# A change to a kernel

A Trainium2 kernel in raw Bass. Each change is traced through the code before it is run; then its result is given, and at the end why.

## The inputs

From the reference program:

~~~python
D_MODEL = 1024
BATCH = 1
SEQ = 1024
DEPTH = 2
GRID_W = 64
CTX_LEN = 256
BRANCH = 256
MIX_WIDTH = 4 * BRANCH
CONV_K = 3
ATT_HEADS = 4
ATT_KV_HEADS = 2
HEAD_DIM = 64
ROPE_THETA = 10000.0
Q_BLOCK = 128
HG_HEADS = 4
HG_DK = BRANCH // HG_HEADS
HG_DV = BRANCH // HG_HEADS
HG_CHUNK = 64
FN_GROUPS = 4
FN_DIM = BRANCH // FN_GROUPS
EPS = 1e-6
IN_SPLITS = (256, 256, 256, 256,
             256, 128, 128, 256,
             256, 256, 256, 256, 256,
             256, 256)
IN_COLS = 3584
DEPTH_2 = 1
N_ATTN_HEADS = 16
QK_NOPE_DIM = 64
QK_ROPE_DIM = 32
V_HEAD_DIM = 64
Q_LORA_RANK = 384
KV_LORA_RANK = 256
ATTN_SCALE = (QK_NOPE_DIM + QK_ROPE_DIM) ** -0.5
N_SSD_HEADS = 16
SSD_HEAD_DIM = 64
SSD_GROUPS = 2
HEADS_PER_GROUP = N_SSD_HEADS // SSD_GROUPS
SSD_STATE = 128
SSD_CONV = 5
SSD_CHUNK = 128
D_INNER = N_SSD_HEADS * SSD_HEAD_DIM
GN = SSD_GROUPS * SSD_STATE
XBC_WIDTH = D_INNER + 2 * GN
ATTN_WIDTH = N_ATTN_HEADS * V_HEAD_DIM
D_FF = 2816
FFN_CONV = 3
def setup_inputs(seed=0):
    out = dict(first_inputs(seed))
    for name, value in second_inputs(seed + 1).items():
        if name != "x":
            out[name + "_2"] = value
    return out
def setup_inputs(seed=0):
    import zlib
    import numpy as np
    out = dict(_drawn_inputs(seed))
    spreads = {}
    factors = {'ctx': 8.0,
     'c_ctx': 6.066,
     'q_norm_g': 8.0,
     'k_norm_g': 8.0,
     'hgrn_lb': 5.538,
     'hgrn_norm_g': 3.657,
     'ctx_2': 3.024,
     'q_norm_2': 8.0,
     'ssd_conv_b_2': 5.704,
     'ssd_d_2': 7.409,
     'ffn_conv_b_2': 8.0}
    for name, (base, spread) in spreads.items():
        noise = np.random.default_rng([zlib.crc32(name.encode()), seed]).standard_normal(out[name].shape)
        drawn = base * np.exp(spread * noise) if base else spread * noise
        out[name] = __import__('jax').numpy.asarray(drawn.astype(out[name].dtype))
    for name, factor in factors.items():
        out[name] = (out[name] * factor).astype(out[name].dtype)
    return out
~~~

## The kernel

This version passes the check below. Parts that the changes do not touch are left out, as marked.

~~~python
import numpy as np
import concourse.bass as bass
import concourse.mybir as mybir
from contextlib import ExitStack
from concourse.alu_op_type import AluOpType as ALU
ACT = mybir.ActivationFunctionType
AX = mybir.AxisListType
F32 = mybir.dt.float32
U32 = mybir.dt.uint32
F32R = mybir.dt.float32r
P = 128
D = 1024
KD = D // P
CTX, LAT = 256, 1024
T = CTX + LAT
NT, CT_, = T // P, CTX // P
BR = 256
EPS = 1e-6
HD = 64
HALF = 512
ALL_BLOCKS = [(0, CTX), (CTX, HALF), (CTX + HALF, HALF)]
LAT_BLOCKS = ALL_BLOCKS[1:]
# ... lines 23 to 37 left out
A_A = A_W + W_SLOTS * W_BYTES
A_B = A_A + NT * D * 4
A_R = A_B + NT * D * 4
A_C = A_R + 77 * 1024
# ... lines 42 to 49 left out
    def sems(self, *names):
        self.n += 1
        return [self.nc.alloc_semaphore(f"{n}_{self.n}") for n in names]
    def done(self, sems):
        self.nc.clear_and_free_semaphores(list(sems))
        self.nc.all_engine_barrier(sem_only=True)
class Layout:
    def __init__(self, k, offset, end):
        self.k, self.o, self.end = k, offset, end
    def __call__(self, name, shape, dt=F32):
        size = int(np.prod(shape[1:])) * 4
        size = (size + 31) // 32 * 32
        assert self.o + size <= self.end, (name, self.o + size - self.end)
        t = self.k.at(name, shape, self.o, dt)
        self.o += size
        return t
class WeightStream:
    def __init__(self, k, chunks, limit, then):
        self.k, self.chunks, self.limit, self.then = k, chunks, limit, then
        self.ring = [k.at(f"w{i}", [P, KD * HALF], A_W + i * W_BYTES) for i in range(W_SLOTS)]
        self.landed = [k.nc.alloc_semaphore(f"weights_landed{i}") for i in range(W_SLOTS)]
        self.products = k.nc.alloc_semaphore("products")
        self.count = 0
        self.end = {}
        self.loaded = 0
        self.taken = 0
    def take(self, n):
        first = self.taken
# ... lines 78 to 81 left out
        _, kt, cols = self.chunks[c]
# ... lines 83 to 98 left out
        src = self.chunks[c][0]
# ... lines 100 to 170 left out
        self.first, self.n_moves = KD, n_moves
# ... lines 172 to 191 left out
    def bank(self, m):
        return self.k.ps[:, 6 + m % 2, :]
# ... lines 194 to 224 left out
        def link(ins):
            ins.then_inc(self.chain, 1)
            n[0] += 1
            dve.wait_ge(self.chain, n[0])
# ... lines 229 to 283 left out
def project_split(k, jobs, *rooms, moves=(), beside=None, banks=8):
    nc, ws, ps = k.nc, k.ws, k.ps
    NX, NW = 2, 3
# ... lines 287 to 343 left out
    def landed(engine, n, upto=99):
# ... lines 345 to 406 left out
                dve.tensor_tensor(xl[i % NX][:, 0:s["tn"]], x_of(s), xh[i % NX][:, 0:s["tn"]].bitcast(F32),
                                  ALU.subtract).then_inc(x_low, 1)
# ... lines 409 to 443 left out
def modulate_normalize(k, tiles, xt, gain):
    nc, ws, ps, d = k.nc, k.ws, k.ps, k.d
    mods, nt = k.mods, len(tiles)
    lay, rows = Layout(k, A_R, A_C), Layout(k, A_B, A_R)
# ... lines 448 to 458 left out
    def bank(n, half):
        return 4 + 2 * (n % 2) + half
    with nc.Block() as block:
        @block.sync
        def _(sp):
            for i, name in enumerate(("c", "c_ctx", "c_2", "c_ctx_2")):
                src = d[name] if len(d[name].shape) == 1 else d[name][0]
# ... lines 466 to 472 left out
        def _(dve):
            def scale(n):
# ... lines 475 to 493 left out
            turned = ps[:, 2, 0:4 * KD].rearrange("p (j q s) -> p j q s", j=2, q=KD)
# ... lines 495 to 559 left out
    k.done(sems + x_in + mods.sems)
class Heads(Beside):
    NH, NQ, HALVES = 6, 4, ((0, 5), (5, 10))
    def __init__(self, k, layer, qkv, qt, kt, v, lay, first):
        self.k, self.layer, self.qkv, self.qt, self.kt, self.v, self.first = k, layer, qkv, qt, kt, v, first
        NH = self.NH
# ... lines 566 to 571 left out
        (self.tables_in, self.chain, self.squared, self.summed, self.mean_done, self.rooted, self.rotated, self.transposed,
         self.out, self.values) = self.sems = k.sems(
# ... lines 574 to 579 left out
    def load(self, sp):
        d, NH = self.k.d, self.NH
        for h in range(NH):
            g = d["q_norm_g"] if h < self.NQ else d["k_norm_g"]
            sp.dma_start(self.gains[:, h, :], g[self.layer:self.layer + 1, :].to_broadcast([P, HD])).then_inc(self.tables_in, 16)
        for t, n in ((self.cos, 0), (self.sin, 1)):
# ... lines 586 to 592 stand in the diff
        stat = self.stat
        for s in range(self.steps):
            for t in self.reduce_at.get(s + 1, ()):
# ... lines 596 to 598 left out
                if t >= 2:
                    act.wait_ge(self.summed, t - 1)
                act.activation(self.sq[t % 2][:, :, :], self.heads(t), ACT.Square).then_inc(self.squared, 1)
# ... lines 602 to 612 stand in the diff
                act.wait_ge(self.mean_done, half + 1)
                act.activation(stat[:, a:b, :], stat[:, a:b, :], ACT.Sqrt).then_inc(self.rooted, 1)
            if s - 2 in self.tile_at:
                t = self.tile_at[s - 2]
                act.wait_ge(self.transposed, t + 1)
                act.copy(self.qt[0:HD, :, t * P:(t + 1) * P],
                         self.k.ps[0:HD, 6, :].rearrange("p (h c) -> p h c", h=self.NQ))
                act.copy(self.kt[0:HD, :, t * P:(t + 1) * P],
                         self.k.ps[0:HD, 7, 0:2 * P].rearrange("p (h c) -> p h c", h=2)).then_inc(self.out, 1)
            yield
    def dve(self, dve, landed):
        n = [0]
        NH, stat = self.NH, self.stat
        def link(ins):
            ins.then_inc(self.chain, 1)
            n[0] += 1
            dve.wait_ge(self.chain, n[0])
# ... lines 630 to 633 left out
        def part(t, p):
# ... lines 635 to 648 left out
            if p == 2:
                link(dve.tensor_tensor(self.t2[:, :, :], x2, c, ALU.mult))
                link(dve.tensor_tensor(x1, o1, self.t1[:, :, :], ALU.subtract))
                dve.tensor_tensor(x2, o2, self.t2[:, :, :], ALU.add).then_inc(self.rotated, 1)
# ... lines 653 to 660 stand in the diff
                if t in (4, 9):
                    a, b = self.HALVES[t // 5]
                    dve.wait_ge(self.summed, t + 1)
                    dve.tensor_scalar(stat[:, a:b, :], stat[:, a:b, :], 1.0 / HD, EPS, ALU.mult, ALU.add
                                      ).then_inc(self.mean_done, 1)
            if s - 1 in self.root_at:
                half = self.root_at[s - 1]
                a, b = self.HALVES[half]
                dve.wait_ge(self.tables_in, 16 * (NH + 2))
# ... lines 670 to 697 left out
def recurrence(k, qk, a, v, o, sums, outputs, lay, mods=None):
    nc, ps, d = k.nc, k.ps, k.d
# ... lines 700 to 703 left out
    first = want.index(True)
# ... lines 705 to 714 left out
    with nc.Block() as block:
# ... lines 716 to 721 left out
        def _(pool):
            def subtract(r, u, g):
# ... lines 724 to 884 left out
        def _(pe):
# ... lines 886 to 918 left out
            def outputs_of(r, u):
# ... lines 920 to 926 left out
                for h in range(4):
                    c, out = h // 2, ps[:, 6 + h % 2, h // 2 * HD:(h // 2 + 1) * HD]
                    pe.matmul(out, r.sc[:, h % 2, c, :], v[:, t, h * HD:(h + 1) * HD], start=(c == 0), stop=False,
                              skip_group_check=True)
# ... lines 931 to 963 left out
def recurrence_norm(k, layer, o, stat, yt, t_from, lay, moves):
    nc, ps, d = k.nc, k.ps, k.d
    gain = lay("gain", [P, 2])
    moved, gain_in, mean_done, rooted, inverted, scaled, transposed, evacuated = sems = k.sems(
# ... lines 968 to 1010 left out
    k.done(sems)
def mixer_layer(k, layer, XT, YT):
# ... lines 1013 to 1019 left out
    def fm(cols, dst, do, toks, ct0=0):
        return dict(mode="fm", x=x, kt=KD, cols=cols, toks=toks, do=do,
                    dst=lambda s, n: dst(s + ct0)[:, toks[n][0]:toks[n][0] + toks[n][1]])
    def tm(cols, dst, do, toks):
        return dict(mode="tm", x=x, kt=KD, cols=cols, toks=toks, do=do, dst=dst)
# ... lines 1025 to 1031 stand in the diff
    rows = [k.at(f"qkv{i}", [P, NT // 2, HALF], yt + 4 * i * T * 4) for i in range(2)]
    def qkv(t, end=None):
        r = rows[t // 5]
        return r[:, t % 5, :] if end is None else r[:, t % 5:t % 5 + end - t, :]
    heads = Heads(k, layer, qkv, qt, kt, v, spare(), KD + 1)
    project_split(k, [tm(HALF, lambda s, n: qkv(n), "copy", all_tiles),
                      fm(BR, lambda c: YT[:, 2 + c, :], "silu", ALL_BLOCKS),
                      dict(fm(HALF, lambda s: gate[:, s % 2, :], "copy", ALL_BLOCKS), second="times_silu",
# ... lines 1040 to 1055 stand in the diff
    done_rows = d["branches"].rearrange("(c p) t -> p c t", p=P)
    project_split(k, [dict(fm(HALF, lambda s: fu[:, s, :] if s < 2 else YT[:, 4 + s, :], "copy", ALL_BLOCKS), silu_from=2)],
                  Layout(k, lay.o, A_C), moves=[(done_rows[:, 2:4, :], YT[:, 2:4, :])], beside=conv)
    lay = Layout(k, A_R + 2 * T * 4, A_C)
    fourier(k, fu, YT, ctx_out, lay, [(done_rows[:, 0:2, :], YT[:, 0:2, :])])
    lay = Layout(k, A_R, A_C)
    a = [lay(f"a{i}", [P, 2, T]) for i in range(2)]
# ... lines 1063 to 1071 left out
                      tm(BR, lambda s, n: v[:, n, :], "copy", all_tiles)],
                  Layout(k, A_B, A_B + 4 * T * 4), Layout(k, lay.o, A_C), beside=gates)
    lay = Layout(k, rest, A_C)
# ... lines 1075 to 1080 left out
def latents_prepare(k, raw, cqT, ckvT, krT, dt, lay, lay2, tables):
    nc, ps, d = k.nc, k.ps, k.d
# ... lines 1083 to 1088 left out
    (in_, squared, mean_done, rooted, chain, scaled, transposed, out_act, out_dve) = sems = k.sems(
# ... lines 1090 to 1123 left out
            def link(ins):
                ins.then_inc(chain, 1)
                n[0] += 1
                dve.wait_ge(chain, n[0])
# ... lines 1128 to 1188 left out
    nc, ps, d = k.nc, k.ps, k.d
# ... lines 1190 to 1194 left out
    ready, copied, swapped, turned, first_half, second_half = sems = k.sems(
        "products_ready", "plain_copied", "swapped", "turned", "first_half", "second_half")
# ... lines 1197 to 1250 left out
        self.sems = k.sems("pair_weights_in0", "pair_weights_in1", "pair_products", "pair_out", "rope_placed",
                           "rows_zeroed", "rows_set", "values_high", "values_low")
# ... lines 1253 to 1255 left out
        self.pv_done, self.q_high, self.q_low, self.k_high, self.k_low = pv_done, q_high, q_low, k_high, k_low
# ... lines 1257 to 1265 left out
        ps, ckvT, cqT = self.k.ps, self.ckvT, self.cqT
# ... lines 1267 to 1287 left out
        ps, Q, Kt, vh = self.k.ps, self.Q, self.Kt, self.V[p % 2][0]
# ... lines 1289 to 1317 left out
        t0 = 4 * (g - 5)
# ... lines 1319 to 1362 left out
        for high, low in V:
# ... lines 1364 to 1370 left out
        self.k, self.dt, self.w_end, self.tot, self.eac, self.acT, self.first = k, dt, w_end, tot, eac, acT, 1
# ... lines 1372 to 1374 left out
        self.ones = lay("ones", [P, P])
        self.ac_high = lay("ac_high", [P, LAT // P, 4, 8], F32R)
        self.split = lay("ac_parts", [P, LAT // P, 4, 4, 8])
# ... lines 1378 to 1382 left out
        for dst, src in ((self.bias, d["ssd_dt_bias_2"]), (self.alog, d["ssd_a_log_2"])):
# ... lines 1384 to 1392 left out
        def link(ins):
            ins.then_inc(self.chain, 1)
            n[0] += 1
            dve.wait_ge(self.chain, n[0])
# ... lines 1397 to 1427 left out
        for half in range(2):
# ... lines 1429 to 1448 left out
        ps = self.k.ps
# ... lines 1450 to 1469 left out
def ssd_scan(k, xs, bt, ct, btm, dt, acT, tri, w_end, tot, eac, y, skip, lay, lay2, room):
    nc, ps, d = k.nc, k.ps, k.d
    NLT = LAT // P
# ... lines 1473 to 1475 left out
    U = NT
    xw = [[room(f"xw{w}{i}", [P, D]) for i in range(2)] for w in range(2)]
    S = [[room(f"s{w}{i}", [P, D]) for i in range(2)] for w in range(2)]
# ... lines 1479 to 1486 left out
     placed, z_ready, exped, w_ready, diag_done, y_out) = sems = k.sems(
# ... lines 1488 to 1661 left out
            def add(t, g, what, done=off_added):
                yt = y[:, t, half(g)]
                if (t, g) in y_at:
                    dve.wait_ge(*y_at[t, g])
                else:
                    first = min(t, NLT - 1 - t)
                    dve.wait_ge(skipped, 4 * first + (2 if t >= NLT // 2 else 0) + g + 1)
                dve.tensor_tensor(yt, what, yt, ALU.add).then_inc(done, 1)
                count[done] += 1
                y_at[t, g] = (done, count[done])
# ... lines 1672 to 1749 left out
def ffn_up(k, XT, G, rooms):
    nc, ps, d, ws = k.nc, k.ps, k.d, k.ws
    NX, NW, NB = 3, 2, LAT // HALF
# ... lines 1753 to 1767 left out
        ws.end[c] = base + PER * (i + 1)
# ... lines 1769 to 1903 left out
    nc, ps, d, ws = k.nc, k.ps, k.d, k.ws
# ... lines 1905 to 1910 left out
    even, odd = lay("even", [P, 2, M]), lay("odd", [P, 2, M])
    both = [[lay(f"sum{i}", [P, 257]), lay(f"difference{i}", [P, 257])] for i in range(2)]
    (tab_in, moved, folded, channels, mid_ready, z_act, z_dve, chain, gated) = sems = k.sems(
        "tables_in", "moved", "folded", "channels", "middle_ready", "z_by_act", "z_by_dve", "dve_chain", "gated")
# ... lines 1915 to 1922 left out
        ws.end[chunk_ctx] = ws.count
# ... lines 1924 to 1928 left out
        ws.end[chunk_lat[b]] = ws.count
    lat = fu[:, :, CTX:T]
    def z_of(n):
        kind, t = items[n]
# ... lines 1933 to 2002 left out
            def link(ins):
                ins.then_inc(chain, 1)
                n[0] += 1
                dve.wait_ge(chain, n[0])
# ... lines 2007 to 2042 left out
    def begin(self, first, last, bank, lay, col=0):
        k, ws = self.k, self.k.ws
        self.first, self.last, self.bank, self.col = first, last, bank, slice(col, col + P)
# ... lines 2046 to 2055 left out
        d, row = self.k.d, i * HALF
        which = 0 if row < 3 * D else 1 if row < M2 else 2
        off = row - (0, 3 * D, M2)[which]
        src = (d["b_mod"][0:1, :], d["b_mod"][1:2, :], d["b_mod_2"][0:1, :])[which]
# ... lines 2060 to 2065 left out
        k, ws, c, j = self.k, self.k.ws, self.chunks[i], i - self.first
        bank = self.bank(j)
# ... lines 2068 to 2081 left out
        k, ws, c, j = self.k, self.k.ws, self.chunks[i], i - self.first
# ... lines 2083 to 2095 left out
class Rooms:
    def __init__(self, *rooms):
        self.rooms = rooms
    def __call__(self, name, shape, dt=F32):
        size = (int(np.prod(shape[1:])) * 4 + 31) // 32 * 32
        room = next(r for r in self.rooms if r.o + size <= r.end)
        return room(name, shape, dt)
# ... lines 2103 to 2106 left out
        self.k, self.y, self.turned, self.gain, self.attn = k, y, turned, gain, attn
# ... lines 2108 to 2116 left out
        self.sems = self.sems + self.z_in
# ... lines 2118 to 2212 left out
def project_normalize(k, y, kt, tiles, sizes, xt, mod_cols, gain, lay, gates, post=None, pre=None, stored=None, beside=None):
    nc, ps, d, ws = k.nc, k.ps, k.d, k.ws
# ... lines 2215 to 2242 left out
    S = len(steps)
# ... lines 2244 to 2258 left out
    sems = k.sems("rows_in", "cols_in", "squared", "rooted", "dve_chain", "scaled", "transposed", "evac_act", "evac_dve",
                  "gate_ready", "x_high", "x_low", "w_high", "w_low", "drained_act", "drained_dve", "gated", "squares_spent")
# ... lines 2261 to 2263 left out
    sems = sems + x_in
    if stored is None:
        stored = k.sems(*[f"sum_stored{i}" for i in range(NS)])
        sems = sems + stored
# ... lines 2268 to 2277 left out
        who, count = drained_of[n]
# ... lines 2279 to 2287 left out
        for kind, j in order:
# ... lines 2289 to 2302 left out
    before = [list(range(nf))] + groups
# ... lines 2304 to 2315 left out
            def link(ins):
                ins.then_inc(chain, 1)
                chained[0] += 1
                dve.wait_ge(chain, chained[0])
                return chained[0]
# ... lines 2321 to 2367 left out
            def add(n):
                w, x = tiles[n], xs[n % NS]
                dve.wait_ge(x_in[n % NS], 16 * (n // NS + 1))
                if w["res"]:
                    if post is not None:
                        dve.wait_ge(gated, n - nf + 1)
                    else:
                        wait_drained(dve, n)
                    step_ready[n, "sum"] = link(dve.tensor_tensor(x[:, :], tmp[(n - nf) % NB][:, :], x[:, :], ALU.add))
                    store_ready[n] = chained[0]
# ... lines 2378 to 2436 left out
                dve.tensor_tensor(xl[i % NX][:, 0:s["tn"]], y(s["kk"], s["t0"], s["tn"]),
                                  xh[i % NX][:, 0:s["tn"]].bitcast(F32), ALU.subtract).then_inc(x_low, 1)
# ... lines 2439 to 2608 left out
                sp.dma_start(xs[n % NS][:, :], tiles[n]["src"]).then_inc(x_in[n % NS], 16)
# ... lines 2610 to 2634 left out
        self.k, self.LB, self.a, self.key, self.first = k, layer > 0, a, key, first
        self.e = [lay(f"e{i}", [P, T]) for i in range(2)]
        self.ones = lay("ones", [P, 1])
        self.lbp = lay("lbp", [P, 2, 4])
        self.g = lay("g", [P, 8, 4])
        self.lb_in, self.dve_chain, self.bounds, self.magnitude, self.shifted, self.act_chain = self.sems = k.sems(
            "bounds_in", "gates_dve_chain", "bounds_ready", "magnitude", "shifted", "gates_act_chain")
# ... lines 2642 to 2651 left out
        def link(ins, sem=self.dve_chain):
            ins.then_inc(sem, 1)
            counts[sem] = counts.get(sem, 0) + 1
            dve.wait_ge(sem, counts[sem])
# ... lines 2656 to 2705 left out
        count = [0]
        def link(ins):
            ins.then_inc(self.act_chain, 1)
            count[0] += 1
            act.wait_ge(self.act_chain, count[0])
# ... lines 2711 to 2756 left out
        self.S = [lay(f"s{n}{i}", [P, 2, HD]) for i in range(2)]
# ... lines 2758 to 2760 left out
        self.bank, self.keys_bank = 2 * direction, 4 + direction
# ... lines 2762 to 2772 left out
        first = self.qk[:, self.direction, self.order[u], :, :]
# ... lines 2774 to 2777 left out
def latent_attention(k, units, lay, scale, pairs):
    nc, ps = k.nc, k.ps
    NPT, NPR, LAG = 2, 4, 3
    kh = [lay(f"k_high{i}", [P, T], F32R) for i in range(2)]
    kl = [lay(f"k_low{i}", [P, T], F32R) for i in range(2)]
    qh = [lay(f"q_high{i}", [P, HALF], F32R) for i in range(2)]
    ql = [lay(f"q_low{i}", [P, HALF], F32R) for i in range(2)]
    prh = [lay(f"probs_high{i}", [P, HALF], F32R) for i in range(NPR)]
    prl = [lay(f"probs_low{i}", [P, HALF], F32R) for i in range(NPR)]
    mx = [lay(f"mx{i}", [P, 4]) for i in range(2)]
    rec = lay("rec", [P, HALF])
    pt = [pairs.krT[:, i * HALF:(i + 1) * HALF] for i in range(NPT)]
# ... lines 2790 to 2793 left out
    U, KEYS = len(units), T // P
    NQ = HALF // P
# ... lines 2796 to 2803 left out
    with nc.Block() as block:
# ... lines 2805 to 2810 left out
            def keys_low(kid, piece):
                w = units[2 * kid]
                a, b = w["rows_max"]
                s = slice(piece * (T // 2), (piece + 1) * (T // 2))
                if piece == 0:
                    pool.wait_ge(k_high, kid + 1)
                    if kid >= 2:
                        pool.wait_ge(st_ready, KEYS * 2 * (kid - 1))
                ins = pool.tensor_tensor(kl[kid % 2][a:b, s], w["k"][a:b, s], kh[kid % 2][a:b, s].bitcast(F32), ALU.subtract)
                ins.then_inc(k_low if piece else k_low_half, 1)
                pool.wait_ge(k_low if piece else k_low_half, kid + 1)
            def queries_low(u):
                w = units[u]
                a, b = w["rows"]
                pool.wait_ge(q_high, u + 1)
                if u >= 2:
                    pool.wait_ge(st_ready, KEYS * (u - 1))
                pool.tensor_tensor(ql[u % 2][a:b, :], w["q"][a:b, :], qh[u % 2][a:b, :].bitcast(F32),
                                   ALU.subtract).then_inc(q_low, 1)
                pool.wait_ge(q_low, u + 1)
# ... lines 2831 to 2856 left out
        def _(pe):
# ... lines 2858 to 2871 left out
            def turn(u):
                r = units[u]["row"]
                pe.wait_ge(maxed, NQ * (u + 1))
                if u >= 1:
                    pe.wait_ge(row_set, u)
                pairs.wait_bank(pe, u)
                for i in range(NQ):
                    mm = pe.matmul(ps[r:r + 1, 3, i * P:(i + 1) * P], mx[u % 2][:, i:i + 1], k.ident[:, :],
                                   start=True, stop=True)
                mm.then_inc(turned, 1)
            def scores(u, i):
                w = units[u]
                r0, r1 = w["rows_max"]
# ... lines 2885 to 2892 left out
                keys = slice(i * P, (i + 1) * P)
                hi, lo = kh[w["kid"] % 2][r0:r1, keys], kl[w["kid"] % 2][r0:r1, keys]
# ... lines 2895 to 2897 left out
            def pv(u, i):
                g = KEYS * u + i
                if i == 0 and u >= 2:
                    pe.wait_ge(normed, u - 1)
                if i == 0:
                    pairs.wait_values(pe, u // 4)
                pe.wait_ge(probs_low, g + 1)
                vh, vl = units[u]["v"](i)
                o = ps[:, 6 + u % 2, :]
                pe.matmul(o, vh, prh[g % NPR][:, :], start=(i == 0), stop=False)
                pe.matmul(o, vl, prh[g % NPR][:, :], start=False, stop=False)
                pe.matmul(o, vh, prl[g % NPR][:, :], start=False, stop=(i == KEYS - 1)).then_inc(pv_done, 1)
# ... lines 2910 to 2973 left out
        def _(dve):
            n = [0]
            pairs.constant_rows(dve)
            def link(ins):
                ins.then_inc(chain, 1)
                n[0] += 1
                dve.wait_ge(chain, n[0])
            def maxima(u, i):
                dve.wait_ge(s_ready, NQ * u + i + 1)
                if i == 0 and u >= 2:
                    dve.wait_ge(turned, u - 1)
                src = ps[:, 0:3, :].rearrange("p a b -> p (a b)")[:, 0:T]
                dve.tensor_reduce(mx[u % 2][:, i:i + 1], src, AX.X, ALU.max).then_inc(maxed, 1)
            def row(u):
                r = units[u]["row"]
                dve.wait_ge(turned, u + 1)
                if u >= 2:
                    dve.wait_ge(st_ready, KEYS * (u - 1))
                dve.wait_ge(q_low, u + 1)
                dve.tensor_scalar(qh[u % 2][r:r + 1, :], ps[r:r + 1, 3, :], -1.0, None, ALU.mult).then_inc(row_high, 1)
                dve.wait_ge(row_high, u + 1)
                dve.scalar_tensor_tensor(ql[u % 2][r:r + 1, :], ps[r:r + 1, 3, :], -1.0,
                                         qh[u % 2][r:r + 1, :].bitcast(F32), ALU.mult, ALU.subtract).then_inc(row_set, 1)
            def normalise(u):
                w = units[u]
                a, b = (64, 0) if w["odd"] else (0, 64)
                bank = 6 + u % 2
                dve.wait_ge(pv_done, KEYS * (u + 1))
                link(dve.reciprocal(rec[a:a + 64, :], ps[b:b + 64, bank, :]))
                dve.tensor_tensor(w["out"], ps[a:a + 64, bank, :], rec[a:a + 64, :], ALU.mult).then_inc(normed, 1)
                dve.wait_ge(normed, u + 1)
            for u in range(U):
                for i in range(NQ):
                    maxima(u, i)
                    if i == 1 and u >= 2:
                        normalise(u - 2)
                row(u)
# ... lines 3011 to 3141 stand in the diff
            def link(ins):
# ... lines 3143 to 3188 stand in the diff
        self.taps = lay("taps", [P, 2, 3])
        self.t = lay("convolved", [P, 2, T])
        self.taps_in, self.chain = self.sems = k.sems("taps_in", "conv_chain")
# ... lines 3192 to 3195 left out
    def dve(self, dve, landed):
        taps, n = self.taps, [0]
        def link(ins):
            ins.then_inc(self.chain, 1)
            n[0] += 1
            dve.wait_ge(self.chain, n[0])
# ... lines 3202 to 3216 left out
def first(k):
# ... lines 3218 to 3224 left out
def build_program(nc, d, out):
    k = K(nc, d, out)
    k.base = (nc.sbuf_base + 31) // 32 * 32
    with ExitStack() as ctx:
# ... lines 3229 to 3233 left out
        scratch = lambda: Layout(k, A_R, A_C)
# ... lines 3235 to 3237 left out
        def rows(name, t):
# ... lines 3239 to 3257 left out
def second_block(k, XA, rows, tile):
# ... lines 3259 to 3279 left out
    Q = [lay(f"q{i}", [P, LAT]) for i in range(2)]
# ... lines 3281 to 3287 left out
    units = []
    for p in range(NH2 // 2):
        for odd in range(2):
            for b in range(2):
                units.append(dict(
                    rows=(0, P) if odd else (0, 96), rows_max=(0, P) if odd else (0, 97), row=32 if odd else 96,
                    odd=odd, nq=HALF, nk=T, q=Q[odd][:, b * HALF:(b + 1) * HALF], k=Kt[odd][:, :], kid=2 * p + odd,
# ... lines 3295 to 3314 left out
    def job(n):
# ... lines 3316 to 3414 left out
~~~

## The check

Each version is built for the chip and then run in the instruction-level simulator with its race detector on. The run must end, and the outputs must be finite and agree with the reference within bounds. A version can fail by a data race, a semaphore race, a deadlock, NaN or inf, wrong values, a read of memory that it has not written, or a refusal by the build. The simulator fills memory that was never written with NaN and refuses most reads of bytes that still belong to an earlier tile.

## Change 1, to the kernel above

~~~diff
--- before.py
+++ after.py
@@ -586,7 +586,7 @@
             sp.dma_start(t[:, :, :], d["rope1"][n].rearrange("(t p) f -> p t f", p=P)).then_inc(self.tables_in, 16)
     def free(self, engine, half):
         engine.wait_ge(self.transposed, self.HALVES[half][1])
-        engine.wait_ge(self.values, 4 * (half + 1))
+        engine.wait_ge(self.values, half + 1)
     def heads(self, t, a=0, b=6):
         return self.qkv(t)[:, a * HD:b * HD].rearrange("p (h e) -> p h e", h=b - a)
     def act(self, act, landed):
@@ -602,11 +602,7 @@
             if s + 1 in self.root_at:
                 half = self.root_at[s + 1]
                 a, b = self.HALVES[half]
-                for g in range(2):
-                    for e in (0, 2):
-                        for t in ((a, b),):
-                            src = self.qkv(a, b)[:, :, (self.NH + g) * HD:(self.NH + g + 1) * HD]
-                            act.copy(self.v[:, a:b, g, e * HD:(e + 1) * HD], src).then_inc(self.values, 1)
+                act.copy(self.v[:, a:b, :], self.qkv(a, b)[:, :, self.NH * HD:(self.NH + 2) * HD]).then_inc(self.values, 1)
             if s in self.root_at:
                 half = self.root_at[s]
                 a, b = self.HALVES[half]
@@ -653,8 +649,6 @@
         for s in range(self.steps):
             if s == 0:
                 dve.memset(self.kt[HD:HD + 1, :, :], 1.0)
-                for g in range(2):
-                    dve.memset(self.v[:, :, g, HD:2 * HD], 1.0)
             for t in self.reduce_at.get(s, ()):
                 dve.wait_ge(self.squared, t + 1)
                 dve.tensor_reduce(stat[:, t, :], self.sq[t % 2][:, :, :], AX.X, ALU.add).then_inc(self.summed, 1)
@@ -1025,7 +1019,7 @@
     lay = Layout(k, A_R, A_C)
     yt = A_A if YT is k.buf[0] else A_B
     qt, kt = lay("qt", [P, 4, T]), lay("kt", [P, 2, T])
-    v = lay("v", [P, NT, 2, 3 * HD])
+    v = lay("v", [P, NT, 2 * HD])
     scratch = lay.o
     spare = lambda: Layout(k, yt + 6 * T * 4, yt + KD * T * 4)
     gate, u = YT[:, 0:2, :], YT[:, 4:6, :]
@@ -1040,16 +1034,12 @@
                            free=lambda engine: heads.free(engine, 0)),
                       dict(fm(HALF, lambda s: u[:, s % 2, :], "copy", ALL_BLOCKS), second="times",
                            free=lambda engine: heads.free(engine, 1))], Layout(k, lay.o, A_C), beside=heads, banks=6)
-    def part(h, t0, tn):
-        g, odd = h // 2, h % 2
-        return dict(odd=odd, v=lambda i: v[:, i, g, odd * HD:odd * HD + P],
-                    out=YT[odd * HD:(odd + 1) * HD, 2 + g, t0:t0 + tn])
-    units = [dict(kid=h // 2, nk=T, q=qt[0:HD, h, t0:t0 + tn], k=kt[:, h // 2, :], parts=[part(h, t0, tn)])
-             for h in range(4) for t0, tn in LAT_BLOCKS]
+    units = [dict(kid=g, nk=T, nq=tn, q=[qt[0:HD, 2 * g + odd, t0:t0 + tn] for odd in range(2)], out=YT[:, 2 + g, t0:t0 + tn])
+             for g in range(2) for t0, tn in LAT_BLOCKS]
     if ctx_out:
-        units += [dict(kid=g, nk=CTX, q=qt[0:HD, 2 * g:2 * g + 2, 0:CTX], k=kt[:, g, :],
-                       parts=[part(2 * g + odd, 0, CTX) for odd in range(2)]) for g in range(2)]
-    branch_attention(k, units, Layout(k, scratch, A_C), spare(), HD ** -0.5)
+        units += [dict(kid=g, nk=CTX, nq=CTX, q=[qt[0:HD, 2 * g + odd, 0:CTX] for odd in range(2)], out=YT[:, 2 + g, 0:CTX])
+                  for g in range(2)]
+    branch_attention(k, units, kt, v, Layout(k, scratch, A_C), spare(), HD ** -0.5)
     lay = Layout(k, A_R, A_C)
     fu = lay("fu", [P, 2, T])
     conv = ConvBranch(k, layer, u, gate, lay)
@@ -3011,131 +3001,211 @@
             for u in range(U - 2, U):
                 normalise(u)
     k.done(sems)
-def branch_attention(k, units, lay, lay2, scale):
+def branch_attention(k, units, kt, v, lay, lay2, scale):
     nc, ps = k.nc, k.ps
-    NPT = 4
-    kh = [lay(f"k_high{i}", [P, T], F32R) for i in range(2)]
-    kl = [lay(f"k_low{i}", [P, T], F32R) for i in range(2)]
-    qh = [lay(f"q_high{i}", [P, HALF], F32R) for i in range(2)]
-    ql = [lay(f"q_low{i}", [P, HALF], F32R) for i in range(2)]
-    pt = [lay2(f"pt{i}", [P, HALF]) for i in range(NPT)]
-    mx = [lay(f"mx{i}", [P, 4]) for i in range(2)]
-    rec = lay2("rec", [P, HALF])
-    (k_high, k_low, q_high, q_low, s_ready, maxed, turned, row_high, row_set, st_ready, exped, pv_done, chain,
-     normed) = sems = k.sems("k_high", "k_low", "q_high", "q_low", "row_scores", "row_maxed", "max_turned",
-                             "max_row_high", "max_row_set", "scores", "probs", "pv", "dve_chain", "normed")
+    NPT, NSB, PART = 6, 3, 2 * P
+    k_all = [lay(f"k_low_high{i}", [P, T], F32R) for i in range(2)]
+    k_one = [lay(f"k_high_one{i}", [P, T], F32R) for i in range(2)]
+    q_two = [[lay(f"q_high_twice{i}{s}", [P, HALF], F32R) for s in range(2)] for i in range(2)]
+    q_row = [[lay(f"q_low_row{i}{s}", [P, HALF], F32R) for s in range(2)] for i in range(2)]
+    mx = [lay(f"mx{i}", [P, 2 * HALF // P], F32R) for i in range(2)]
+    ones = lay("ones", [P, HD])
+    rooms = Rooms(lay2, lay)
+    pt = [kt.rearrange("p g t -> p (g t)")[:, i * HALF:(i + 1) * HALF] for i in range(5)]
+    pt += [rooms(f"pt{i}", [P, HALF])[:, :] for i in range(NPT - len(pt))]
+    acc = [[rooms(f"acc{i}{s}", [P, HALF]) for s in range(2)] for i in range(2)]
+    late = [rooms(f"late{s}", [P, HALF]) for s in range(2)]
+    rec = late[0]
+    (k_high, k_low, k_both, q_high, q_low, set_, s_ready, maxed, st_ready, exped, pv_done, added, late_done,
+     summed, chain, inverted, normed) = sems = k.sems(
+        "k_high", "k_low", "k_both", "q_high", "q_low", "ones_set", "row_scores", "row_maxed",
+        "scores", "probs", "pv", "probs_added", "late_added", "probs_summed", "dve_chain", "sums_inverted", "normed")
+    row_set = [k.sems(*[f"max_row_set{i}{s}" for s in range(2)]) for i in range(2)]
     U = len(units)
-    q0, k0 = [0], [0]
-    for u in units:
-        q0.append(q0[-1] + HALF // P)
-        k0.append(k0[-1] + u["nk"] // P)
-    def piece(tile, a, b, w):
-        t = tile[a:b, :]
-        return t if len(w["parts"]) == 1 else t.rearrange("p (h t) -> p h t", h=len(w["parts"]))
+    steps_of = [w["nk"] // P for w in units]
+    s0, r0 = [0], [0]
+    for w in units:
+        s0.append(s0[-1] + w["nk"] // P)
+        r0.append(r0[-1] + 2 * w["nq"] // P)
+    row_sets = [16 * sum(w["nq"] // P for w in units[u % 2:u + 1:2]) for u in range(U)]
+    STEPS = [(u, i) for u in range(U) for i in range(steps_of[u])]
+    LONG = T // P
+    def tile_no(u, i, s):
+        return 2 * (s0[u] + i) + s
+    def early(u):
+        return steps_of[u] - 2 if steps_of[u] == LONG else steps_of[u]
+    def adds(u):
+        return 2 * (early(u) - 1 + (steps_of[u] == LONG))
+    a0 = [0]
+    for u in range(U):
+        a0.append(a0[-1] + adds(u))
+    def rows_at(u, i):
+        if u + 1 >= U:
+            return []
+        rows = r0[u + 2] - r0[u + 1]
+        if steps_of[u] < LONG:
+            return [2 * i, 2 * i + 1]
+        ends = [0, 1, 2, 4, 5, 6, 8, 8, 8, 8] if rows == 8 else [0, 1, 2, 3, 4, 4, 4, 4, 4, 4]
+        return list(range(ends[i - 1] if i else 0, ends[i]))
+    def row_place(u, r):
+        per = units[u]["nq"] // P
+        return r // per, r % per * P
+    def last_tile(u):
+        return tile_no(u, steps_of[u] - 1, 1)
+    ring, jobs = {}, []
+    for g, (u, i) in enumerate(STEPS):
+        for s in range(2):
+            ring[u, i, s] = len(jobs)
+            jobs.append(("tile", tile_no(u, i, s) + 1))
+        if g % 2 == 0 and g >= 2 and STEPS[g - 2][1] == 0 and STEPS[g - 2][0] >= 1:
+            ring["sum", STEPS[g - 2][0] - 1] = len(jobs)
+            jobs.append(("sum", STEPS[g - 2][0]))
+    for u in (U - 2, U - 1):
+        if ("sum", u) not in ring:
+            ring["sum", u] = len(jobs)
+            jobs.append(("sum", u + 1))
+    def bank(*job):
+        return 3 + ring[job] % NSB
+    def wait_ring(pe, *job):
+        n = ring[job] - NSB
+        if n >= 0:
+            kind, count = jobs[n]
+            pe.wait_ge(exped if kind == "tile" else inverted, count)
     with nc.Block() as block:
         @block.sync
         def _(sp):
-            k.ws.load_until(sp, k.ws.taken)
+            for u, w in enumerate(units):
+                for s in range(2):
+                    per = w["nq"] // P
+                    sp.wait_ge(maxed, r0[u] + (s + 1) * per)
+                    if u >= 2:
+                        sp.wait_ge(st_ready, last_tile(u - 2) + 1)
+                    for j in range(per):
+                        sp.dma_start(q_row[u % 2][s][HD:HD + 1, j * P:(j + 1) * P].bitcast(F32),
+                                     mx[u % 2][:, s * per + j:s * per + j + 1].bitcast(F32)).then_inc(row_set[u % 2][s], 16)
+                if u == 0:
+                    k.ws.load_until(sp, k.ws.taken)
         @block.gpsimd
         def _(pool):
-            split = set()
-            for u, w in enumerate(units):
-                kid = w["kid"]
-                if kid not in split:
-                    split.add(kid)
-                    pool.tensor_copy(kh[kid][0:HD + 1, :], w["k"][0:HD + 1, :]).then_inc(k_high, 1)
-                    pool.wait_ge(k_high, kid + 1)
-                    pool.tensor_tensor(kl[kid][0:HD + 1, :], w["k"][0:HD + 1, :], kh[kid][0:HD + 1, :].bitcast(F32),
-                                       ALU.subtract).then_inc(k_low, 1)
+            n = 0
+            for u in range(U):
                 if u >= 2:
-                    pool.wait_ge(st_ready, k0[u - 1])
-                high, low = piece(qh[u % 2], 0, HD, w), piece(ql[u % 2], 0, HD, w)
-                pool.tensor_copy(high, w["q"]).then_inc(q_high, 1)
-                pool.wait_ge(q_high, u + 1)
-                pool.tensor_tensor(low, w["q"], high.bitcast(F32), ALU.subtract).then_inc(q_low, 1)
+                    pool.wait_ge(summed, u - 1)
+                for i in range(1, early(u)):
+                    for s in range(2):
+                        a, m = acc[u % 2][s][:, 0:units[u]["nq"]], tile_no(u, i, s)
+                        pool.wait_ge(exped, m + 1)
+                        first = a if i > 1 else pt[tile_no(u, 0, s) % NPT][:, 0:units[u]["nq"]]
+                        if i > 1:
+                            pool.wait_ge(added, n - 1)
+                        pool.tensor_tensor(a, first, pt[m % NPT][:, 0:units[u]["nq"]], ALU.add).then_inc(added, 1)
+                        n += 1
+                if steps_of[u] == LONG:
+                    for s in range(2):
+                        pool.wait_ge(late_done, 2 * u + s + 1)
+                        pool.wait_ge(added, n - 1)
+                        pool.tensor_tensor(acc[u % 2][s][:, :], acc[u % 2][s][:, :], late[s][:, :], ALU.add).then_inc(added, 1)
+                        n += 1
         @block.tensor
         def _(pe):
-            def row_scores(u, i):
-                w = units[u]
-                g = q0[u] + i
-                if i == 0:
-                    pe.wait_ge(k_high, w["kid"] + 1)
-                    pe.wait_ge(q_high, u + 1)
+            def row_scores(u, r):
+                w, (s, c) = units[u], row_place(u, r)
+                g = r0[u] + r
+                if r == 0:
+                    pe.wait_ge(k_both, w["kid"] + 1)
+                    pe.wait_ge(k_low, w["kid"] + 1)
+                pe.wait_ge(q_high, 2 * u + s + 1)
                 if g >= 1:
                     pe.wait_ge(maxed, g)
                 for b in range(0, w["nk"], HALF):
                     n = min(HALF, w["nk"] - b)
-                    mm = pe.matmul(ps[:, b // HALF, 0:n], qh[u % 2][0:HD, i * P:(i + 1) * P],
-                                   kh[w["kid"]][0:HD, b:b + n], start=True, stop=True)
+                    mm = pe.matmul(ps[:, b // HALF, 0:n], q_two[u % 2][s][:, c:c + P], k_all[w["kid"]][:, b:b + n],
+                                   start=True, stop=True)
                 mm.then_inc(s_ready, 1)
-            def turn(u):
-                pe.wait_ge(maxed, q0[u + 1])
-                if u >= 1:
-                    pe.wait_ge(row_set, u)
-                for i in range(HALF // P):
-                    mm = pe.matmul(ps[HD:HD + 1, 3, i * P:(i + 1) * P], mx[u % 2][:, i:i + 1], k.ident[:, :],
-                                   start=True, stop=True)
-                mm.then_inc(turned, 1)
-            def scores(u, i):
+            def scores(u, i, s):
                 w = units[u]
-                g = k0[u] + i
                 if i == 0:
-                    pe.wait_ge(k_low, w["kid"] + 1)
-                    pe.wait_ge(q_low, u + 1)
-                    pe.wait_ge(row_set, u + 1)
-                if g >= 2:
-                    pe.wait_ge(exped, g - 1)
-                o = ps[:, 4 + g % 2, :]
+                    pe.wait_ge(q_low, 2 * u + s + 1)
+                    pe.wait_ge(row_set[u % 2][s], row_sets[u])
+                wait_ring(pe, u, i, s)
+                o, nq = ps[:, bank(u, i, s), 0:w["nq"]], w["nq"]
                 keys = slice(i * P, (i + 1) * P)
-                hi, lo = kh[w["kid"]][0:HD + 1, keys], kl[w["kid"]][0:HD + 1, keys]
-                pe.matmul(o, hi, qh[u % 2][0:HD + 1, :], start=True, stop=False)
-                pe.matmul(o, hi, ql[u % 2][0:HD + 1, :], start=False, stop=False)
-                pe.matmul(o, lo, qh[u % 2][0:HD + 1, :], start=False, stop=True).then_inc(st_ready, 1)
+                pe.matmul(o, k_all[w["kid"]][:, keys], q_two[u % 2][s][:, 0:nq], start=True, stop=False)
+                pe.matmul(o, k_one[w["kid"]][0:HD + 1, keys], q_row[u % 2][s][0:HD + 1, 0:nq], start=False, stop=True
+                          ).then_inc(st_ready, 1)
             def pv(u, i):
                 w = units[u]
-                g, n = k0[u] + i, w["nk"] // P
+                pe.wait_ge(exped, tile_no(u, i, 1) + 1)
                 if i == 0 and u >= 2:
                     pe.wait_ge(normed, u - 1)
-                pe.wait_ge(exped, g + 1)
-                m = HALF // len(w["parts"])
-                for j, part in enumerate(w["parts"]):
-                    mm = pe.matmul(ps[:, 6 + u % 2, j * m:(j + 1) * m], part["v"](i), pt[g % NPT][:, j * m:(j + 1) * m],
-                                   start=(i == 0 and j == 0), stop=(i == n - 1), skip_group_check=True)
+                for c in range(0, w["nq"], PART):
+                    for s in range(2):
+                        mm = pe.matmul(ps[s * HD:(s + 1) * HD, 6 + u % 2, c:c + PART], v[:, i, w["kid"] * HD:(w["kid"] + 1) * HD],
+                                       pt[tile_no(u, i, s) % NPT][:, c:c + PART], start=(i == 0 and c == 0),
+                                       stop=(i == steps_of[u] - 1), skip_group_check=True)
                 mm.then_inc(pv_done, 1)
-            len_of = lambda u: units[u]["nk"] // P
-            for i in range(HALF // P):
-                row_scores(0, i)
-            turn(0)
-            for u, w in enumerate(units):
-                n = w["nk"] // P
-                ahead = list(range(HALF // P)) if u + 1 < U else []
-                to_turn = u + 1 < U
-                for i in range(n):
-                    scores(u, i)
-                    if i >= 2:
-                        pv(u, i - 2)
-                    elif u >= 1:
-                        pv(u - 1, len_of(u - 1) - 2 + i)
-                    if ahead and i in (1, 2, 5, 6):
-                        row_scores(u + 1, ahead.pop(0))
-                    elif not ahead and to_turn:
-                        turn(u + 1)
-                        to_turn = False
-                for i in ahead:
-                    row_scores(u + 1, i)
-                if to_turn:
-                    turn(u + 1)
-            for i in range(2):
-                pv(U - 1, len_of(U - 1) - 2 + i)
+            def sums(u):
+                w = units[u]
+                if u == 0:
+                    pe.wait_ge(set_, 1)
+                pe.wait_ge(added, a0[u + 1])
+                wait_ring(pe, "sum", u)
+                for c in range(0, w["nq"], PART):
+                    for s in range(2):
+                        mm = pe.matmul(ps[s * HD:(s + 1) * HD, bank("sum", u), c:c + PART], ones[:, :],
+                                       acc[u % 2][s][:, c:c + PART], start=(c == 0), stop=True, skip_group_check=True)
+                mm.then_inc(summed, 1)
+            for n in range(r0[1]):
+                row_scores(0, n)
+            for g, (u, i) in enumerate(STEPS):
+                for s in range(2):
+                    scores(u, i, s)
+                for n in rows_at(u, i):
+                    row_scores(u + 1, n)
+                if g % 2 == 0 and g >= 2:
+                    for b in (g - 2, g - 1):
+                        pv(*STEPS[b])
+                    if STEPS[g - 2][1] == 0 and STEPS[g - 2][0] >= 1:
+                        sums(STEPS[g - 2][0] - 1)
+            for b in (len(STEPS) - 2, len(STEPS) - 1):
+                pv(*STEPS[b])
+            for u in (U - 2, U - 1):
+                if ring["sum", u] >= ring["sum", U - 1] or steps_of[u] < LONG and u == U - 2:
+                    sums(u)
         @block.scalar
         def _(act):
+            def keys(g):
+                act.copy(k_one[g][0:HD + 1, :], kt[0:HD + 1, g, :]).then_inc(k_high, 1)
+                act.copy(k_all[g][HD:P, :], kt[0:HD, g, :]).then_inc(k_both, 1)
+            def queries(u, s):
+                w = units[u]
+                if u >= 2:
+                    act.wait_ge(st_ready, last_tile(u - 2) + 1)
+                    act.wait_ge(q_low, 2 * (u - 2) + s + 1)
+                act.copy(q_two[u % 2][s][0:HD, 0:w["nq"]], w["q"][s])
+                act.copy(q_two[u % 2][s][HD:P, 0:w["nq"]], w["q"][s]).then_inc(q_high, 1)
+            keys(units[0]["kid"])
+            queries(0, 0)
+            queries(0, 1)
+            keys(1 - units[0]["kid"])
+            act.wait_ge(k_both, 2)
+            act.wait_ge(k_low, 2)
             for u, w in enumerate(units):
-                for i in range(w["nk"] // P):
-                    g = k0[u] + i
-                    act.wait_ge(st_ready, g + 1)
-                    if g >= NPT:
-                        act.wait_ge(pv_done, g - NPT + 1)
-                    act.activation(pt[g % NPT][:, :], ps[:, 4 + g % 2, :], ACT.Exp, scale=scale).then_inc(exped, 1)
+                for i in range(steps_of[u]):
+                    for s in range(2):
+                        m = tile_no(u, i, s)
+                        if u + 1 < U and i == 0:
+                            queries(u + 1, s)
+                        act.wait_ge(st_ready, m + 1)
+                        if m >= NPT:
+                            uu, ii = STEPS[(m - NPT) // 2]
+                            act.wait_ge(pv_done, s0[uu] + ii + 1)
+                            if ii < early(uu):
+                                act.wait_ge(added, a0[uu] + 2 * (max(ii, 1) - 1) + s + 1)
+                            else:
+                                act.wait_ge(late_done, 2 * uu + s + 1)
+                        act.activation(pt[m % NPT][:, 0:w["nq"]], ps[:, bank(u, i, s), 0:w["nq"]], ACT.Exp, scale=scale
+                                       ).then_inc(exped, 1)
         @block.vector
         def _(dve):
             n = [0]
@@ -3143,46 +3213,67 @@
                 ins.then_inc(chain, 1)
                 n[0] += 1
                 dve.wait_ge(chain, n[0])
-            def maxima(u, i):
-                w = units[u]
-                dve.wait_ge(s_ready, q0[u] + i + 1)
-                if i == 0 and u >= 2:
-                    dve.wait_ge(turned, u - 1)
+            def maxima(u, r):
+                w, g = units[u], r0[u] + r
+                dve.wait_ge(s_ready, g + 1)
+                if r == 0 and u >= 2:
+                    for done in row_set[u % 2]:
+                        dve.wait_ge(done, row_sets[u - 2])
                 nb = (w["nk"] + HALF - 1) // HALF
                 src = ps[:, 0:nb, :].rearrange("p a b -> p (a b)")[:, 0:w["nk"]]
-                dve.tensor_reduce(mx[u % 2][:, i:i + 1], src, AX.X, ALU.max).then_inc(maxed, 1)
-            def row(u):
-                dve.wait_ge(turned, u + 1)
+                dve.tensor_reduce(mx[u % 2][:, r:r + 1], src, AX.X, ALU.max, negate=True).then_inc(maxed, 1)
+            def keys_low(g):
+                dve.wait_ge(k_high, g + 1)
+                dve.tensor_tensor(k_all[g][0:HD, :], kt[0:HD, g, :], k_one[g][0:HD, :].bitcast(F32), ALU.subtract
+                                  ).then_inc(k_low, 1)
+            def queries_low(u, s):
+                w = units[u]
+                dve.wait_ge(q_high, 2 * u + s + 1)
                 if u >= 2:
-                    dve.wait_ge(st_ready, k0[u - 1])
-                dve.wait_ge(q_low, u + 1)
-                dve.tensor_scalar(qh[u % 2][HD:HD + 1, :], ps[HD:HD + 1, 3, :], -1.0, None, ALU.mult).then_inc(row_high, 1)
-                dve.wait_ge(row_high, u + 1)
-                dve.scalar_tensor_tensor(ql[u % 2][HD:HD + 1, :], ps[HD:HD + 1, 3, :], -1.0,
-                                         qh[u % 2][HD:HD + 1, :].bitcast(F32), ALU.mult, ALU.subtract).then_inc(row_set, 1)
+                    dve.wait_ge(st_ready, last_tile(u - 2) + 1)
+                dve.tensor_tensor(q_row[u % 2][s][0:HD, 0:w["nq"]], w["q"][s], q_two[u % 2][s][0:HD, 0:w["nq"]].bitcast(F32),
+                                  ALU.subtract).then_inc(q_low, 1)
+            def add_late(u):
+                for s in range(2):
+                    a, b = (tile_no(u, LONG - 2 + j, s) for j in range(2))
+                    dve.wait_ge(exped, b + 1)
+                    if u >= 1:
+                        dve.wait_ge(added, a0[u])
+                    dve.tensor_tensor(late[s][:, :], pt[a % NPT], pt[b % NPT], ALU.add).then_inc(late_done, 1)
             def normalise(u):
                 w = units[u]
-                bank, m = 6 + u % 2, HALF // len(w["parts"])
-                dve.wait_ge(pv_done, k0[u + 1])
-                for j, part in enumerate(w["parts"]):
-                    a, b = (64, 0) if part["odd"] else (0, 64)
-                    c = slice(j * m, (j + 1) * m)
-                    link(dve.reciprocal(rec[a:a + 64, c], ps[b:b + 64, bank, c]))
-                    link(dve.tensor_tensor(rec[a:a + 64, c], rec[a:a + 64, c], part["out"], ALU.mult))
-                    last = dve.tensor_tensor(part["out"], ps[a:a + 64, bank, c], rec[a:a + 64, c], ALU.mult)
-                    if j + 1 < len(w["parts"]):
-                        link(last)
-                last.then_inc(normed, 1)
+                r = rec[:, 0:w["nq"]]
+                dve.wait_ge(summed, u + 1)
+                dve.wait_ge(pv_done, s0[u + 1])
+                dve.reciprocal(r, ps[:, bank("sum", u), 0:w["nq"]]).then_inc(inverted, 1)
+                dve.wait_ge(inverted, u + 1)
+                link(dve.tensor_tensor(r, r, w["out"], ALU.mult))
+                dve.tensor_tensor(w["out"], ps[:, 6 + u % 2, 0:w["nq"]], r, ALU.mult).then_inc(normed, 1)
                 dve.wait_ge(normed, u + 1)
-            for u in range(U):
-                for i in range(HALF // P):
-                    maxima(u, i)
-                    if i == 1 and u >= 2:
-                        normalise(u - 2)
-                row(u)
-            for u in range(max(U - 2, 0), U):
+            dve.memset(ones[:, :], 1.0).then_inc(set_, 1)
+            keys_low(units[0]["kid"])
+            for r in range(r0[1]):
+                maxima(0, r)
+                if r < 2:
+                    queries_low(0, r)
+                if r == 2:
+                    keys_low(1 - units[0]["kid"])
+            normalised = 0
+            for g, (u, i) in enumerate(STEPS):
+                if i == 0 and u >= 1 and steps_of[u - 1] == LONG:
+                    add_late(u - 1)
+                for m in rows_at(u, i):
+                    maxima(u + 1, m)
+                if u + 1 < U and i < 2:
+                    queries_low(u + 1, i)
+                if g % 2 and g >= 3 and STEPS[g - 3][1] == 0 and STEPS[g - 3][0] >= 1:
+                    normalise(STEPS[g - 3][0] - 1)
+                    normalised += 1
+            if steps_of[U - 1] == LONG:
+                add_late(U - 1)
+            for u in range(normalised, U):
                 normalise(u)
-    k.done(sems)
+    k.done(sems + row_set[0] + row_set[1])
 class ConvBranch(Beside):
     def __init__(self, k, layer, u, gate, lay):
         self.k, self.layer, self.u, self.gate, self.first = k, layer, u, gate, 0
~~~

### Trace

1. The diff, hunk by hunk.
   - `free`: the `values` threshold goes from 4*(half+1) to half+1.
   - `Heads.act`: four copies per half into a padded `v` become one copy per half.
   - `Heads.dve`: the memset of ones in `v` goes.
   - `mixer_layer`: `v` becomes [P, NT, 128]; units become pairs of heads.
   - `branch_attention`: new tiles, probabilities stored over `kt`, banks 0-2 row scores, 3-5 a ring, 6-7 PV, the max row moved by DMA, probability sums on GpSimd and the tensor engine.
   - The vector queue is rewritten to match, and `k.done` frees `row_set` too.

2. `values`. The old loop gave 2*2*1 = 4 increments per half, the new copy gives 1, and `free` waits for 1 and 2. Shapes: `qkv(0,5)[:, :, 384:512]` is [P,5,128] and `v[:, 0:5, :]` is [P,5,128]. The only reader of the removed ones was the old PV slice. The new denominator comes from `ones`, set by `dve.memset(ones...)`, and `sums(0)` waits `set_` 1. Lines 596-598 are left out, but the copy keeps its place.

3. Space, in bytes. `scratch` is at 20480 + 10240 + 5120 = 35840 of 78848, so `lay` has 43008. k_all and k_one take 20480, q_two and q_row 16384, mx 64, ones 256: 37184. `spare()` is 2*1280*4 = 10240, five tiles of 2048. Seven are wanted (pt 1, acc 4, late 2), so two fall into `lay`: 41280. It fits by 1728. The flattened `kt` has 2560 columns, exactly five pt tiles.

4. Arithmetic. k_all holds low in 0-63 and high in 64-127; q_two holds q_high twice: together k·q_high. k_one·q_row gives k_high·q_low plus 1 times the negated max. Row 64 of k_one is the `kt` memset of 1.0, copied by `kt[0:HD + 1]`. Row 64 of q_row comes from the DMA. The first PE reader waits `row_set`, `q_low`, and `k_low`, which itself follows `k_high`. All rows are written.

5. Does exp overwrite `kt` too early? ACT waits `k_both` 2 and `k_low` 2 before the first exp. `keys_low(1)` runs after `maxima(0,2)`, and the ACT increments needed to reach it (`k_high`, `k_both`, `q_high`) all come before the first exp, so no exp is needed to reach it. No cycle.

6. Start of the queues. ACT: keys(0), queries(0,0), queries(0,1), keys(1). PE row_scores(0,0) needs k_both 1, k_low 1, q_high 1. DVE: keys_low(0), maxima 0, queries_low(0,0), and so on to 8 maxima. Sync sends four columns at `maxed` 4 and four at 8; each `row_set[0][s]` reaches 64 = row_sets[0].

7. Can `row_set` be met by mixed increments? Unit 2's DMAs on `row_set[0]` start after `st_ready` reaches last_tile(0)+1, hence after the PE's wait for 64. DVE's wait for row_sets[0] comes before maxima(2,0), which those DMAs also need. With context the totals are 64, 128, 160. Each waits for the full total, as the Trainium skill's DMA page requires.

8. Ring by hand, with context: s0 = 0,10,20,30,40,42,44. Jobs are tiles of steps 0 to 12 (indices 0-25), sum 0 at 26, step 13 at 27-28, step 14 at 29-30. Index 29 waits `inverted` 1. DVE at g=13 does maxima(2, 2 and 3), then normalise(0), needing `summed` 1 from g=12 and `pv_done` 10 from the batch at g=10. PE issues row_scores at g=13 before step 14's wait, so the queues meet.

9. Probability tiles. Tile m waits for tile m-6, three steps back. At even g step g-3 was issued in the batch at g-2; at odd g in the batch at g-1. PE never needs a later exp for those. The GpSimd side: tile (uu,0) needs a0+s+1, its add at i=1; tile (uu,3) needs a0+4+s+1, indices 4 and 5. Steps 8 and 9 of a long unit wait `late_done` 2uu+s+1. The counts agree with adds = 2*(8-1+1) = 16.

10. `acc`: add n waits `added` n-1, and the previous add on that accumulator has index n-2, so its completion is covered. That matters because the Trainium skill lists same-engine waits as often required. Unit u waits `summed` u-1 before reusing acc[u%2].

11. `rec = late[0]`: are they in conflict? normalise(0) writes it after `summed` 1, so GpSimd has already consumed late. add_late(1) at g=20 follows normalise(0)'s `normed` wait. add_late(u) also waits `added` a0[u]. Closed.

12. The end. With context, sum 3 falls at g=42, and GpSimd's unit 5 waits `summed` 4, which it satisfies. Step 43's tiles wait for unit 4's add at i=1, independent of sum 3. PE then runs pv 42, 43, sums(4) (waits `inverted` 4, met by DVE at g=43) and sums(5). Without context U=4: sums 0-2 in the loop, the final test skips u=2 and issues 3; DVE normalises 3 at the end. rows_at(4,0) = [0,1] and rows_at(4,1) = [2,3], four rows of a 256-wide unit.

13. PSUM. pv starts only at i=0, c=0 for each half of the partitions. Halves 0-63 and 64-127 are separate quadrants, so the second start does not clear the first's bits, and c=256 overwrites on clear bits: the zero-region rule in the Trainium skill's PSUM page. Bank 6+u%2 is reused after `normed` u-1. Ring banks wait `exped` or `inverted`; banks 0-2 wait `maxed`. GpSimd touches no PSUM, and the final multiply has one PSUM input.

14. Operand rules. The DMA goes from [128,1] to [1,128], both sides F32 through bitcast, partition only in dim 0, 4-byte pieces, far below the descriptor limit. Whether the builder objects to the differing shapes or to a max reduction with `negate=True` into F32R is not shown; the Trainium skill does not say. Reduction by max sums nothing.

15. Weighing: no race, cycle or unwritten read was found. The residual risk is the builder's view of the column-to-row DMA. The riskiest new access is probabilities written over `kt`, closed by `act.wait_ge(k_both, 2)` and `act.wait_ge(k_low, 2)`. The forecast is that it passes.

Verdict before the run: it passes the check (chance of passing: 82 in 100).

### Result

The version passed the check.

## Why change 1 passed

A near version failed with a data race:

~~~text
RaceCondition: Single-core race (core 0)
WRITE(kt_34_705) without proper synchronization with prior op READ(kt_34_705) which is Activation instruction #294, but this WRITE is only synchronized with Activation instructions through #293.
Prior Instruction I-4015 : ACT TensorCopy out=[dt.float32r@k_low_high1_60_2993_set+81920:[[1280, 64], [1, 1280]]] in=[dt.float32@kt_34_705_set+1280:[[2560, 64], [1, 1280]]]  update:S[k_both_81]++1
Current Instruction I-4026 : ACT Activation wait:S[scores_81]>=3 out=[dt.float32@kt_34_705_set+1024:[[2560, 128], [1, 512]]] in=[dt.float32@ps_set+2560:[[4096, 128], [1, 512]], 0, 0.125, 0] func=ActivationFunctionType.Exp  update:S[probs_81]++1
~~~

From that version to this one:

~~~diff
--- before.py
+++ after.py
@@ -3189,4 +3189,5 @@
             queries(0, 1)
             keys(1 - units[0]["kid"])
+            act.wait_ge(k_both, 2)
             act.wait_ge(k_low, 2)
             for u, w in enumerate(units):
~~~

The easiest place to break is the reuse of `kt` as probability storage. `pt` entry 2 covers `kt` columns 1024 to 1535, and key group 1 starts at column 1280. `keys(g)` reads `kt` twice: into `k_one`, with `k_high`, and into `k_all`, with `k_both`. DVE's `keys_low` waits only `k_high`, so `act.wait_ge(k_low, 2)` covers the Activation copies up to the first one of group 1, not the second one of group 1. PE's early units use `kid` 0 and wait only `k_both` 1.

The near version lacks `act.wait_ge(k_both, 2)`. Its message names the pair: I-4015, the copy into `k_low_high1` that reads from element 1280 and updates `k_both`, and I-4026, the Exp waiting for scores 3 that writes 512 elements from element 1024. The write is ordered only through Activation instruction #293, one short of #294; that #293 is the `k_one` copy is likely, as the message does not name it.

The deciding rule, as the message applies it here: for these two Activation instructions the later write needs a wait or an explicit drain covering the earlier read. With the added wait, both copies of both groups have completed before any exp is issued.

The trace in hindsight. Step 5 decided it: it asked whether exp overwrites `kt` too early and closed this with the `k_both` and `k_low` waits; step 15 named the same access as the riskiest. It did not spell out why `k_low` alone is insufficient. The recount agrees: 1728 bytes left, sum 0 at ring index 26, `row_set` totals 64, 128 and 160, 16 adds per long unit, sum 4 waiting for `inverted` 4. Step 2 leaned on left-out lines 596-598. Step 14 left the builder's view of the column-to-row DMA and of `negate=True` into F32R open; the pass settles both for the build and simulator, while a chip run is not run.

To carry over. When a buffer is reused as scratch for a later stage, list every instruction that still reads its old contents and check that a wait covers each one, including reads on the same engine that signal a different semaphore.
